# A change to a kernel

A Trainium2 kernel in raw Bass. Each change is traced through the code before it is run; then its result is given, and at the end why.

## The inputs

From the reference program:

~~~python
D_MODEL = 1024
BATCH = 1
SEQ = 256
DEPTH = 2
BRANCH_W = 512
N_BRANCH = 3
CONV_K = 3
POOL_WINDOWS = (2, 4, 8, 16)
N_POOL_GROUPS = 4
POOL_GROUP_W = BRANCH_W // N_POOL_GROUPS
N_HEADS = 8
N_KV_HEADS = 2
HEAD_DIM = 64
KV_W = N_KV_HEADS * HEAD_DIM
WINDOW = 128
BLOCK = 128
ROPE_THETA = 10000.0
NEG_INF = -1e30
D_FF = 3584
N_EXPERTS = 8
TOP_K = 2
D_FF_EXPERT = 1792
PLE_DIM = 256
EPS = 1e-6
OFF_CONV_C = BRANCH_W
OFF_CONV_U = 2 * BRANCH_W
OFF_POOL = 3 * BRANCH_W
OFF_Q = OFF_POOL + BRANCH_W
OFF_K = OFF_Q + N_HEADS * HEAD_DIM
OFF_V = OFF_K + KV_W
OFF_GATE = OFF_V + KV_W
D_IN = OFF_GATE + N_BRANCH * D_MODEL
kernel_name = 'hybrid_conv_pool_swa_moe_trunk'
_drawn_inputs = setup_inputs
def setup_inputs(seed: int = 0) -> dict:
    key = jax.random.key(seed)
    ks = jax.random.split(key, 24)
    def nrm(k, shape, scale):
        return jax.random.normal(k, shape, jnp.float32) * scale
    def gain(k, shape):
        return 1.0 + 0.01 * jax.random.normal(k, shape, jnp.float32)
    n_dense = (DEPTH + 1) // 2
    n_moe = DEPTH // 2
    return {
        'x': nrm(ks[0], (BATCH, SEQ, D_MODEL), 1.0),
        'p': nrm(ks[1], (DEPTH, BATCH, SEQ, PLE_DIM), 1.0),
        'positions': jnp.broadcast_to(jnp.arange(SEQ, dtype=jnp.int32), (BATCH, SEQ)),
        'norm_mix_g': gain(ks[2], (DEPTH, D_MODEL)),
        'w_in': nrm(ks[3], (DEPTH, D_MODEL, D_IN), D_MODEL ** -0.5),
        'conv_w': nrm(ks[4], (DEPTH, CONV_K, BRANCH_W), CONV_K ** -0.5),
        'pool_w': nrm(ks[5], (DEPTH, N_POOL_GROUPS, POOL_GROUP_W, POOL_GROUP_W), POOL_GROUP_W ** -0.5),
        'pool_scale': 1.0 + 0.1 * jax.random.normal(ks[6], (DEPTH, BRANCH_W), jnp.float32),
        'attn_sinks': nrm(ks[7], (DEPTH, N_HEADS), 1.0),
        'w_branch': nrm(ks[8], (DEPTH, N_BRANCH, BRANCH_W, D_MODEL), BRANCH_W ** -0.5),
        'w_out': nrm(ks[9], (DEPTH, D_MODEL, D_MODEL), D_MODEL ** -0.5),
        'norm_ffn_g': gain(ks[10], (DEPTH, D_MODEL)),
        'ffn_w_gu': nrm(ks[11], (n_dense, D_MODEL, 2 * D_FF), D_MODEL ** -0.5),
        'ffn_w_down': nrm(ks[12], (n_dense, D_FF, D_MODEL), D_FF ** -0.5),
        'moe_router': nrm(ks[13], (n_moe, D_MODEL, N_EXPERTS), D_MODEL ** -0.5),
        'moe_w_gu': nrm(ks[14], (n_moe, N_EXPERTS, D_MODEL, 2 * D_FF_EXPERT), D_MODEL ** -0.5),
        'moe_w_down': nrm(ks[15], (n_moe, N_EXPERTS, D_FF_EXPERT, D_MODEL), D_FF_EXPERT ** -0.5),
        'norm_ple_g': gain(ks[16], (DEPTH, D_MODEL)),
        'ple_w_proj': nrm(ks[17], (DEPTH, PLE_DIM, D_MODEL), PLE_DIM ** -0.5),
        'ple_w_gate': nrm(ks[18], (DEPTH, D_MODEL, D_MODEL), D_MODEL ** -0.5),
        'final_norm_g': gain(ks[19], (D_MODEL,)),
    }
def setup_inputs(seed=0):
    import zlib
    import numpy as np
    out = dict(_drawn_inputs(seed))
    spreads = {}
    factors = {'norm_mix_g': 2.716,
     'attn_sinks': 19.205,
     'norm_ffn_g': 13.046,
     'norm_ple_g': 200.0,
     'final_norm_g': 182.558,
     'p': 3.937,
     'ple_w_proj': 3.944,
     'ple_w_gate': 5.795}
    for name, (base, spread) in spreads.items():
        noise = np.random.default_rng([zlib.crc32(name.encode()), seed]).standard_normal(out[name].shape)
        drawn = base * np.exp(spread * noise) if base else spread * noise
        out[name] = __import__('jax').numpy.asarray(drawn.astype(out[name].dtype))
    for name, factor in factors.items():
        out[name] = (out[name] * factor).astype(out[name].dtype)
    return out
~~~

## The kernel

This version passes the check below. Parts that the changes do not touch are left out, as marked.

~~~python
from contextlib import ExitStack
import numpy as np
import concourse.bass as bass
from concourse import mybir
F32 = mybir.dt.float32
F32R = mybir.dt.float32r
I32 = mybir.dt.int32
U32 = mybir.dt.uint32
ALU = mybir.AluOpType
ACT = mybir.ActivationFunctionType
AX = mybir.AxisListType
P = 128
D = 1024
SEQ = 256
NB = SEQ // P
KD = D // P
DEPTH = 2
BW = 512
CH = BW // P
HEADS, KV_HEADS, HD = 8, 2, 64
HALF = HD // 2
D_FF = 3584
EXPERTS = 8
D_FFE = 1792
PLE = 256
EPS = 1e-6
NEG = -1e30
OFF_POOL, OFF_Q, OFF_K, OFF_GATE = 1536, 2048, 2560, 2816
RAW, SPLIT = 7, 3
TILE = 2048
BODY_F = 7
BODY_TILES = 3 * BODY_F
MIX, ATT, ATT_OUT = 2, 1, 11
PROJ_BANKS = [(0, 2), (0, 4)]
SCATTER_BANKS = (2, 0)
T_CHAN = 3
T_GATE = T_CHAN + 8
T_OUT = T_GATE + 18
FFN_BODIES = [D_FF // (256 * BODY_F), EXPERTS]
T_FFN = [T_OUT + 4, T_OUT + 5]
T_PROJ = [T_FFN[0] + BODY_TILES * FFN_BODIES[0], T_OUT + 4]
T_PLE = [T_PROJ[0] + 1, T_FFN[1] + BODY_TILES * FFN_BODIES[1]]
LAYER_T0 = [0, T_PLE[0] + 4]
N_TILES = LAYER_T0[1] + T_PLE[1] + 4
def swiglu_blocks(moe, kind, f):
    if moe:
        return (0,) if kind == "" else ()
    if f:
        return (0, 1) if kind == "" else ()
    return {"a": (), "b": (0,), "": (1,)}[kind]
# ... lines 51 to 72 left out
def turn_order(n):
    if n % 4 == 1:
        return [(b, half) for half in range(2) for b in range(NB)]
    return [(b, half) for b in range(NB) for half in range(2)]
def turn_bank(blk, half):
    return (6, 4)[half] + blk
def trunk(nc, x, p, positions, norm_mix_g, w_in, conv_w, pool_w, pool_scale, attn_sinks, w_branch,
# ... lines 80 to 82 left out
    with ctx:
        def sb(name, shape, dt=F32):
            return ctx.enter_context(nc.sbuf_tensor(name, shape, dt))
        def sem(name):
            return ctx.enter_context(nc.semaphore(name))
        raw = sb("raw", [P, RAW, TILE])
        split = sb("split", [P, SPLIT, 2, TILE], F32R)
        X = sb("X", [P, NB, D])
        Y = sb("Y", [P, NB, D])
        M = sb("M", [P, NB, D])
        g_row = sb("g_row", [P, D])
        hT = sb("hT", [P, 2, KD, SEQ], F32R)
# ... lines 95 to 110 left out
        router_sb = sb("router_sb", [P, KD, EXPERTS])
# ... lines 112 to 145 left out
        G = sb("G", [P, NB, P], F32R)
        GT = sb("GT", [P, SEQ], F32R)
# ... lines 148 to 165 left out
        ps = ctx.enter_context(nc.psum_tensor("ps", [P, 8, 512], F32))
        landed = [sem(f"landed{i}") for i in range(RAW)]
        hi_ready, lo_ready, tile_used = sem("hi_ready"), sem("lo_ready"), sem("tile_used")
# ... lines 169 to 171 left out
        pos_in, small_in, g_in = sem("pos_in"), sem("small_in"), sem("g_in")
# ... lines 173 to 178 left out
        turned, hT_hi, hT_lo = sem("turned"), sem("hT_hi"), sem("hT_lo")
        p_turned, pT_hi, pT_lo = sem("p_turned"), sem("pT_hi"), sem("pT_lo")
# ... lines 181 to 184 left out
        conv_v, pool_step, rcount_ready = sem("conv_v"), sem("pool_step"), sem("rcount_ready")
# ... lines 186 to 220 left out
        STREAMS = {1: (landed, hi_ready, lo_ready, tile_used),
                   2: (landed2, hi_ready2, lo_ready2, tile_used2)}
        def slot(t, s, n):
            return split[:, t % SPLIT, s, :].rearrange("p (k n) -> p k n", n=n)
        def raw_slot(t, n):
            return raw[:, t % RAW, :].rearrange("p (k n) -> p k n", n=n)
        def wait_product(eng, b, last, signal, n, t, i=0, per=0, stream=1):
            if b == last:
                eng.wait_ge(STREAMS[stream][3], t + 1 + i * per)
            else:
                eng.wait_ge(signal, n)
        def wait_half(eng, b, nh, signal, n0, t, i=0, per=0):
            if (b, nh) == (NB - 1, 1):
                eng.wait_ge(tile_used, t + 1 + i * per)
            else:
                eng.wait_ge(signal, n0 + 2 * b + nh + 1)
        def cols(nh):
            return slice(nh * 512, (nh + 1) * 512)
        def scores_of(u):
            return sc[:, :] if u % 3 == 2 else tmp[:, u % 3 * 512:(u % 3 + 1) * 512]
        def halves(a):
            return a.rearrange("p (h n) -> p h n", h=2)
        def two_banks(b0):
            return ps[:, b0:b0 + 2, :]
        block = ctx.enter_context(nc.Block())
        @block.sync
        def _(sp):
            def fetch(t, parts, i=0, per=0, stream=1):
                land, _, lo, _ = STREAMS[stream]
                if t >= RAW:
                    sp.wait_ge(lo, t - RAW + 1 + i * per)
                for dst, src in parts:
                    sp.dma_start(dst, src).then_inc(land[t % RAW], 32 // len(parts))
            def rows(w, k0, nk, c0, n):
                return w[k0 * P:(k0 + nk) * P, c0:c0 + n].rearrange("(k p) n -> p k n", p=P)
# ... lines 256 to 273 left out
            def experts(stream, t0):
                with sp.Fori(0, EXPERTS) as e:
                    gu = moe_w_gu[0, bass.ds(e, 1)].rearrange("e k n -> (e k) n")
                    dn = moe_w_down[0, bass.ds(e, 1)].rearrange("e k n -> (e k) n")
                    ffn(stream, t0, gu, dn, D_FFE, 0, e)
            for b in range(NB):
                sp.dma_start(X[:, b, :], x[0, b * P:(b + 1) * P, :]).then_inc(x_in[b], 16)
            for l in range(DEPTH):
# ... lines 282 to 304 left out
                if l:
# ... lines 306 to 308 left out
                    with sp.If(more > 0):
                        sp.wait_ge(lo_ready, u)
                        for land in landed2:
                            sp.sem_inc(land, 32 * (BODY_TILES // RAW))
# ... lines 313 to 323 left out
        def on_all(row):
            return row.broadcast_to([P, row.shape[-1]])
        @block.gpsimd
        def _(pool):
# ... lines 328 to 347 left out
            pool.wait_ge(consts, 9)
            def layer_loads(l):
                if l:
                    pool.wait_ge(mixed_done, l)
                    pool.wait_ge(pool_lo, 2 * l)
                    pool.wait_ge(conv_lo, 2 * l)
                    pool.wait_ge(probs, 6 * l)
                pool.dma_start(poolw_sb[:, :, :], pool_w[l].rearrange("g c d -> c g d")).then_inc(small_in, 16)
                for k in range(3):
                    pool.dma_start(convw_sb[:, :, k], conv_w[l, k].rearrange("(c p) -> p c", p=P),
                                   allow_slow_non_contiguous=True
                                   ).then_inc(small_in, 16)
                pool.dma_start(pscale_sb[:, :], pool_scale[l].rearrange("(c p) -> p c", p=P),
                               allow_slow_non_contiguous=True
                               ).then_inc(small_in, 16)
                pool.dma_start(sinks_sb[:, :], on_all(attn_sinks[l:l + 1, :])).then_inc(small_in, 16)
            def rms(n):
                for b in range(NB):
                    pool.wait_ge(ms_ready, 2 * (NB * n + b + 1))
                    pool.tensor_scalar(rstd[:, b:b + 1], ms[:, b, 0:1], ms[:, b, 1:2], EPS, ALU.add, ALU.add
                                       ).then_inc(ms_plus, 1)
                    pool.wait_ge(ms_plus, NB * n + b + 1)
                    pool.tensor_tensor(rstd[:, b:b + 1], rstd[:, b:b + 1], power[:, :], ALU.pow
                                       ).then_inc(rstd_ready, 1)
                if n + 1 < len(gains):
                    pool.wait_ge(y_ready, 2 * NB * (n + 1))
                    pool.dma_start(g_row[:, :], on_all(gains[n + 1])).then_inc(g_in, 16)
            def pooling(l):
                step = CH * (CH + 1) // 2 + 2 * CH
                n = l * step
                def chain(ins, n):
                    ins.then_inc(pool_step, 1)
                    pool.wait_ge(pool_step, n)
                pool.wait_ge(conv_v, 2 * (l + 1))
                for g in range(CH):
                    pool.wait_ge(chan_out, 2 * l + g // 2 + 1)
                    if g:
                        pool.wait_ge(pooled_ready, CH * l + g)
                    src, w = upool[:, g, :], 1
                    for k in range(g + 1):
                        dst = wsum[:, k % 2, :]
                        n += 1
                        chain(pool.tensor_tensor(dst[:, 16:], src[:, 16:], src[:, 16 - w:16 - w + SEQ], ALU.add), n)
                        src, w = dst, 2 * w
                    n += 1
                    chain(pool.tensor_scalar(wsum[:, (g + 1) % 2, 16:], src[:, 16:], 1.0 / w, None, ALU.mult), n)
                    n += 1
                    mean = wsum[:, (g + 1) % 2, :]
                    chain(pool.tensor_tensor(mean[:, 16:15 + w], src[:, 16:15 + w], rcount[:, 0:w - 1],
                                             ALU.mult), n)
                    pool.tensor_tensor(pooled[:, g, :], mean[:, 16:], upool[:, g, 16:], ALU.subtract
                                       ).then_inc(pooled_ready, 1)
            layer_loads(0)
            pool.wait_ge(rcount_ready, 1)
            pool.dma_start(router_sb[:, :, :],
                           moe_router[0].rearrange("(k p) e -> p k e", p=P)).then_inc(small_in, 16)
            for l in range(DEPTH):
                for n in range(3):
                    if l and n == 2:
                        pool.wait_ge(logit_done, NB)
                        pool.memset(ye[:, :, :].bitcast(U32), 0).then_inc(ye_lo[1], 2)
                        pool.memset(GT[:, :].bitcast(U32), 0).then_inc(gT_ready[1], 1)
                    if n == 1:
                        pooling(l)
                    rms(3 * l + n)
                    if l == 0 and n == 1:
                        layer_loads(1)
                        pool.wait_ge(pooled_ready, CH)
                        pool.dma_start(p_sb, p[1, 0].rearrange("(b p) n -> p b n", p=P)).then_inc(p_in[1], 16)
            rms(6)
        @block.scalar
        def _(act):
            def split_hi(t, i=0, per=0, stream=1):
                land, hi, _, used = STREAMS[stream]
                visits = BODY_TILES // RAW if per else 0
                act.wait_ge(land[t % RAW], 32 * (t // RAW + 1) + i * (32 * visits))
                if t >= SPLIT:
                    act.wait_ge(used, t - SPLIT + 1 + i * per)
                act.activation(split[:, t % SPLIT, 0, :], raw[:, t % RAW, :], ACT.Copy).then_inc(hi, 1)
            def turn_hi(n, places=None):
                for at, (b, half) in enumerate(turn_order(n)):
                    if places is None or at in places:
                        act.wait_ge(turned, 4 * n + at + 1)
                        act.activation(hT[:, 0, 4 * half:4 * half + 4, b * P:(b + 1) * P],
                                       ps[:, turn_bank(b, half), :].rearrange("p (k n) -> p k n", k=4),
                                       ACT.Copy).then_inc(hT_hi, 1)
            def mean_square(b, nh, ready, count):
                act.wait_ge(ready, count)
                act.activation(Y[:, b, cols(nh)], X[:, b, cols(nh)], ACT.Square, scale=D ** -0.5,
                               accum_out=ms[:, b, nh:nh + 1]).then_inc(ms_ready, 1)
            def yn_hi_of(b):
                act.wait_ge(y_ready, 2 * (NB * 4 + b + 1))
                act.activation(yn[:, 0, b], Y[:, b, :], ACT.Copy).then_inc(yn_hi, 1)
            def proj_out_of(l, b):
                wait_half(act, b, 1, proj_done, 3 * l, LAYER_T0[l] + T_PROJ[l])
                act.activation(halves(M[:, b, :]), two_banks(PROJ_BANKS[l][b]), ACT.Copy
                               ).then_inc(proj_out, 1)
            def p_hi(l, bank):
                act.wait_ge(p_turned, l + 1)
                act.activation(pT[:, 0], ps[:, bank, :].rearrange("p (k n) -> p k n", k=2), ACT.Copy
                               ).then_inc(pT_hi, 1)
            def softmax_exp(l, u):
                nh, n = (4, P) if u < 2 else (2, SEQ)
                h0 = 4 * u if u < 2 else 2 * (u - 2)
                act.wait_ge(masked, 6 * l + u + 1)
                for h in range(nh):
                    s = scores_of(u)[:, h * n:(h + 1) * n]
                    act.activation(s, s, ACT.Exp, bias=nmx[:, u % 2, h:h + 1],
                                   accum_out=den[:, u % 2, h:h + 1])
                act.activation(esk[:, u % 2, 0:nh], esk[:, u % 2, 0:nh], ACT.Exp).then_inc(exped, 1)
            def body(s, nb, moe, t0, i, last_split):
# ... lines 459 to 461 left out
                for step, kind, f in body_schedule(moe):
# ... lines 463 to 480 left out
                    elif step == "gather":
                        gather_hi(s, 2 + i * 2)
                    elif step == "close" and moe:
                        act.wait_ge(STREAMS[stream][3], t0 + BODY_TILES + i * BODY_TILES)
                        act.wait_ge(ws_ready[s], 1 + i)
# ... lines 486 to 488 left out
            def gather_hi(s, n):
                for half in range(2):
                    act.wait_ge(gathered[s], n + half + 1)
                    act.activation(xe[:, 0, 4 * half:4 * half + 4, :],
                                   ps[:, 2 + half, :].rearrange("p (k n) -> p k n", k=4), ACT.Copy
                                   ).then_inc(xe_hi[s], 1)
            def experts(s, t0):
                gather_hi(s, 0)
                if s == 2:
                    act.wait_ge(tile_used, LAYER_T0[1] + T_PLE[1])
                    act.sem_inc(hi_ready2, BODY_TILES)
                    for t in range(2):
                        split_hi(BODY_TILES + t, stream=2)
                with act.Fori(0, EXPERTS - 1) as e:
                    body(s, 1, True, t0, e, 2)
                body(s, 1, True, t0, EXPERTS - 1, 0)
            act.dma_start(pos_i[:, :], positions[0].rearrange("(b p) -> p b", p=P),
                          allow_slow_non_contiguous=True).then_inc(pos_in, 16)
            act.dma_start(freq[:, :], on_all(inv_freq)).then_inc(pos_in, 16)
            act.dma_start(g_row[:, :], on_all(gains[0])).then_inc(g_first, 16)
            act.dma_start(p_sb, p[0, 0].rearrange("(b p) n -> p b n", p=P)).then_inc(p_in[0], 16)
            for b in range(NB):
                for nh in range(2):
                    mean_square(b, nh, x_in[b], 16)
            p_hi(0, 0)
            turn_hi(0)
            split_hi(0)
            act.wait_ge(rope_ang, 1)
            act.activation(sin2[:, :, 1, :], ang[:, 0], ACT.Sin).then_inc(rope_ready, 1)
            act.activation(sin2[:, :, 0, :], ang[:, 0], ACT.Sin, scale=-1.0).then_inc(rope_ready, 1)
            act.activation(cos1[:, :, :], ang[:, 1], ACT.Sin).then_inc(rope_ready, 1)
            split_hi(1)
            for l in range(DEPTH):
                t0 = LAYER_T0[l]
                for j in range(T_CHAN):
                    split_hi(t0 + j + 2)
                for b in range(NB):
                    wait_product(act, b, NB - 1, kv_done, l + 1, t0 + 2)
                    act.activation(v_sb[:, b, :], ps[:, b, P:2 * P], ACT.Copy).then_inc(v_ready, 1)
                for j in range(8):
                    split_hi(t0 + T_CHAN + j + 2)
                    if j < 2:
                        act.wait_ge(tile_used, t0 + T_CHAN + j + 1)
                        act.activation(c_sb[:, 2 * j:2 * j + 2, :],
                                       ps[:, 2 + j, :].rearrange("p (c n) -> p c n", c=2), ACT.Copy
                                       ).then_inc(c_copied, 1)
                    if j in (4, 5):
                        act.wait_ge(conv_y, 2 * l + j - 3)
                        act.activation(brv[:, 0, 2 * (j - 4):2 * (j - 4) + 2, :], ctmp, ACT.Copy
# ... lines 538 to 544 left out
                    if j in (6, 7):
                        act.wait_ge(tile_used, t0 + T_CHAN + j + 1)
                        act.activation(upool[:, 2 * (j - 6):2 * (j - 6) + 2, 16:],
                                       ps[:, j - 2, :].rearrange("p (c n) -> p c n", c=2), ACT.Copy
                                       ).then_inc(chan_out, 1)
                for c in range(6):
                    for step in range(3):
                        split_hi(t0 + T_GATE + 3 * c + step + 2)
                        at = 3 * c + step
                        if 0 <= at - ATT - 2 < 6:
# ... lines 555 to 576 left out
                if l == 0:
                    act.activation(router_split[:, :, 0], router_sb[:, :, :], ACT.Copy).then_inc(router_hi, 1)
                turn_hi(4 * l + 1)
                for i in range(3):
# ... lines 581 to 645 left out
        def _(dve):
            done = [0]
            def chain(ins):
                done[0] += 1
                ins.then_inc(dve_step, 1)
                dve.wait_ge(dve_step, done[0])
            def split_lo(t, i=0, per=0, stream=1):
                _, hi, lo, _ = STREAMS[stream]
                dve.wait_ge(hi, t + 1 + i * per)
                dve.tensor_tensor(split[:, t % SPLIT, 1, :], raw[:, t % RAW, :],
                                  split[:, t % SPLIT, 0, :].bitcast(F32), ALU.subtract).then_inc(lo, 1)
            def norm(n, b):
                if n:
                    dve.wait_ge(g_in, 16 * n)
                else:
                    dve.wait_ge(g_first, 16)
                dve.wait_ge(rstd_ready, NB * n + b + 1)
                for nh in range(2):
                    dve.scalar_tensor_tensor(out=Y[:, b, cols(nh)], in0=X[:, b, cols(nh)],
                                             scalar=rstd[:, b:b + 1], in1=g_row[:, cols(nh)],
                                             op0=ALU.mult, op1=ALU.mult).then_inc(y_ready, 1)
            def turn_lo(n, places=None):
                for at, (b, half) in enumerate(turn_order(n)):
                    if places is None or at in places:
                        dve.wait_ge(hT_hi, 4 * n + at + 1)
                        ks = slice(4 * half, 4 * half + 4)
                        dve.tensor_tensor(hT[:, 1, ks, b * P:(b + 1) * P],
                                          ps[:, turn_bank(b, half), :].rearrange("p (k n) -> p k n", k=4),
                                          hT[:, 0, ks, b * P:(b + 1) * P].bitcast(F32), ALU.subtract
                                          ).then_inc(hT_lo, 1)
            def yn_lo_of(b):
                dve.wait_ge(yn_hi, b + 1)
                dve.tensor_tensor(yn[:, 1, b], Y[:, b, :], yn[:, 0, b].bitcast(F32), ALU.subtract
                                  ).then_inc(yn_lo, 1)
            def p_lo(l, bank):
                dve.wait_ge(pT_hi, l + 1)
                dve.tensor_tensor(pT[:, 1], ps[:, bank, :].rearrange("p (k n) -> p k n", k=2),
                                  pT[:, 0].bitcast(F32), ALU.subtract).then_inc(pT_lo, 1)
            def add_half_to_x(b, nh, bank, signal):
                dve.tensor_tensor(X[:, b, cols(nh)], ps[:, bank, :], X[:, b, cols(nh)], ALU.add
                                  ).then_inc(signal, 1)
            def add_to_x(b, b0, signal):
                dve.tensor_tensor(halves(X[:, b, :]), two_banks(b0), halves(X[:, b, :]), ALU.add
                                  ).then_inc(signal, 1)
# ... lines 690 to 706 left out
            def take_probs(l, u):
                dve.wait_ge(pr_turned, 6 * l + u + 1)
                dve.tensor_copy(prT[:, :, :], ps[:, 7, :].rearrange("p (c n) -> p c n", c=4)
                                ).then_inc(prT_ready, 1)
# ... lines 711 to 727 left out
            def scale_probs(l, u):
                nh = 4 if u < 2 else 2
                dve.wait_ge(exped, 6 * l + u + 1)
                chain(dve.tensor_tensor(rden[:, 0:nh], den[:, u % 2, 0:nh], esk[:, u % 2, 0:nh], ALU.add))
                chain(dve.reciprocal(rden[:, 0:nh], rden[:, 0:nh]))
                s3 = scores_of(u).rearrange("p (h n) -> p h n", h=nh)
                for h in range(nh):
                    ins = dve.tensor_scalar(s3[:, h, :], s3[:, h, :], rden[:, h:h + 1], None, ALU.mult)
                ins.then_inc(probs, 1)
            def build_g(s, col, signal):
                for b in range(NB):
                    ins = dve.tensor_scalar(G[:, b, :], slot_row[:, :], rank[:, b, bass.ds(col, 1)], None,
                                            ALU.is_equal)
                ins.then_inc(signal, 1)
            def gather_lo(s, n):
                for half in range(2):
                    dve.wait_ge(xe_hi[s], n + half + 1)
                    ks = slice(4 * half, 4 * half + 4)
                    dve.tensor_tensor(xe[:, 1, ks, :], ps[:, 2 + half, :].rearrange("p (k n) -> p k n", k=4),
                                      xe[:, 0, ks, :].bitcast(F32), ALU.subtract).then_inc(xe_lo[s], 1)
# ... lines 748 to 788 left out
            def experts(s, t0):
                dve.sem_inc(x_ffn[s], 1)
                if s == 2:
# ... lines 792 to 796 left out
                    for t in range(2):
                        split_lo(BODY_TILES + t, stream=2)
                with dve.Fori(0, EXPERTS - 1) as e:
                    body(s, 1, True, t0, e, 2)
# ... lines 801 to 804 left out
            PI = float(np.pi)
            def parts(value, bits, count):
                got = []
                for _ in range(count):
                    e = int(np.floor(np.log2(abs(value))))
                    q = 2.0 ** (e - bits + 1)
                    got.append(float(np.floor(value / q) * q))
                    value -= got[-1]
                return got
            dve.wait_ge(pos_in, 32)
            chain(dve.tensor_copy(pos_f[:, :], pos_i[:, :]))
            for b in range(NB):
                ins = dve.tensor_scalar(ang[:, 0, b, :], freq[:, :], pos_f[:, b:b + 1], None, ALU.mult)
            chain(ins)
            for period, bits, count in ((4096 * 2 * PI, 7, 6), (2 * PI, 11, 4)):
                chain(dve.tensor_scalar(turns[:, 0], ang[:, 0], 1.0 / period, 12582912.0, ALU.mult, ALU.add))
                chain(dve.tensor_scalar(turns[:, 0], turns[:, 0], -12582912.0, None, ALU.add))
                for part in parts(period, bits, count):
                    chain(dve.scalar_tensor_tensor(out=ang[:, 0], in0=turns[:, 0], scalar=-part, in1=ang[:, 0],
                                                   op0=ALU.mult, op1=ALU.add))
            chain(dve.tensor_scalar(ang[:, 1], ang[:, 0], PI / 2, None, ALU.add))
            chain(dve.tensor_scalar(turns[:, 1], ang[:, 1], PI, -2 * PI, ALU.is_gt, ALU.mult))
            chain(dve.tensor_tensor(ang[:, 1], ang[:, 1], turns[:, 1], ALU.add))
            dve.tensor_scalar(ang[:, :, :, :], ang[:, :, :, :], 3.1415925, -3.1415925, ALU.min, ALU.max
                              ).then_inc(rope_ang, 1)
            dve.wait_ge(consts, 9)
            chain(dve.tensor_scalar(rcount[:, :], slot_row[:, 0:16], 1.0, None, ALU.add))
            dve.reciprocal(rcount[:, :], rcount[:, :]).then_inc(rcount_ready, 1)
            for b in range(NB):
                norm(0, b)
            p_lo(0, 0)
            turn_lo(0)
            split_lo(0)
            split_lo(1)
            for l in range(DEPTH):
                t0 = LAYER_T0[l]
                for j in range(2):
                    split_lo(t0 + j + 2)
                if l == 0:
                    dve.wait_ge(rope_ready, 3)
                for b in range(NB):
                    wait_product(dve, b, NB - 1, q_done, l + 1, t0 + 1)
                    rotate(ps[:, 4 + b, :], [q_rot[:, b, :].rearrange("p (h d) -> p h d", h=HEADS)], HEADS, b, 4 * l + b)
                split_lo(t0 + 4)
                for b in range(NB):
                    wait_product(dve, b, NB - 1, kv_done, l + 1, t0 + 2)
                    dve.wait_ge(v_ready, NB * l + b + 1)
                    rotate(ps[:, b, 0:P], [kdup[:, b, :, c, :] for c in range(2)], KV_HEADS, b,
                           4 * l + NB + b)
                chain(dve.memset(vpad[:, :, 0:2], 0.0))
                for j in range(8):
                    split_lo(t0 + T_CHAN + j + 2)
                    cs = slice(2 * (j % 2), 2 * (j % 2) + 2)
                    if j in (2, 3):
                        dve.wait_ge(tile_used, t0 + T_CHAN + j + 1)
                        dve.wait_ge(c_copied, 2 * l + j - 1)
                        dve.tensor_tensor(vpad[:, cs, 2:], ps[:, 4 + j, :].rearrange(
                            "p (c n) -> p c n", c=2), c_sb[:, cs, :], ALU.mult).then_inc(conv_v, 1)
                    if j in (4, 5):
                        dve.wait_ge(small_in, 16 + 96 * (l + 1))
                        dve.wait_ge(conv_v, 2 * l + j - 3)
                        for c in range(2):
# ... lines 867 to 869 left out
                            for k in (1, 2):
                                chain(dve.scalar_tensor_tensor(
                                    out=cacc[:, c, :], in0=vpad[:, ch, k:k + SEQ],
                                    scalar=convw_sb[:, ch, k:k + 1], in1=cacc[:, c, :],
                                    op0=ALU.mult, op1=ALU.add))
                        dve.wait_ge(tile_used, t0 + T_CHAN + j + 1)
                        dve.tensor_tensor(ctmp, ps[:, j - 2, :].rearrange("p (c n) -> p c n", c=2), cacc,
                                          ALU.mult).then_inc(conv_y, 1)
# ... lines 878 to 1037 left out
        def _(pe):
            def product(dst, lh, rh, start, stop):
                pe.matmul(dst, lh[0], rh[0], start=start, stop=False)
                pe.matmul(dst, lh[0], rh[1], start=False, stop=False)
                return pe.matmul(dst, lh[1], rh[0], start=False, stop=stop)
            def pair(buf, *index):
                return [buf[(slice(None), s) + index] for s in range(2)]
            def tile_pair(t, n, k, cols):
                return [slot(t, s, n)[:, k, cols] for s in range(2)]
            def turn(n, src, ready, places=None):
                for at, (b, half) in enumerate(turn_order(n)):
                    if places is None or at in places:
                        pe.wait_ge(*ready(b, half))
                        for k in range(4):
                            ins = pe.transpose(ps[:, turn_bank(b, half), k * P:(k + 1) * P],
                                               src[:, b, (4 * half + k) * P:(4 * half + k + 1) * P],
                                               ident[:, :])
                        ins.then_inc(turned, 1)
            def y_of(n):
                return lambda b, half: (y_ready, 2 * (NB * n + b) + half + 1)
            def turn_p(l, bank):
                pe.wait_ge(p_in[l], 16)
                for k in range(2):
                    for b in range(NB):
                        ins = pe.transpose(ps[:, bank, k * SEQ + b * P:k * SEQ + (b + 1) * P],
                                           p_sb[:, b, k * P:(k + 1) * P], ident[:, :])
                ins.then_inc(p_turned, 1)
            def tokens(b):
                return slice(b * P, (b + 1) * P)
            def wide(t, tiles, n_tiles, lhs, banks, ready, done=None, between=None):
                for b in range(NB):
                    for condition in ready(b):
                        pe.wait_ge(*condition)
                    for i in tiles:
                        if b == 0:
                            pe.wait_ge(lo_ready, t + i + 1)
                        for nh in range(2):
                            for k in range(2):
# ... lines 1076 to 1082 left out
                        if b == NB - 1:
                            ins.then_inc(tile_used, 1)
            def att_scores(l, u):
                b = 0 if u < 2 else 1
# ... lines 1087 to 1098 left out
            def att_turn(l, u):
                pe.wait_ge(probs, 6 * l + u + 1)
                if u:
                    pe.wait_ge(prT_ready, 6 * l + u)
                for i in range(4):
                    ins = pe.transpose(ps[:, 7, i * P:(i + 1) * P], scores_of(u)[:, i * P:(i + 1) * P],
                                       ident[:, :])
                ins.then_inc(pr_turned, 1)
# ... lines 1107 to 1124 left out
            def first_chunk(t0, i):
                for b in range(NB):
                    pe.wait_ge(hT_lo, 8 + 2 * (b + 1))
                    for half in range(2):
                        if b == 0:
                            pe.wait_ge(lo_ready, t0 + half + 1 + i * BODY_TILES)
                        for k in range(4):
                            ins = product(ps[:, 4 + b, :], pair(hT, 4 * half + k, tokens(b)),
# ... lines 1133 to 1137 left out
                        if b == NB - 1:
                            ins.then_inc(tile_used, 1)
                    if b == 0:
                        ins.then_inc(gu_done, 1)
            def turn_chunk(s, nb, f, i):
                pe.wait_ge(act_ready[s], nb * (f + 1) + i * (nb * BODY_F))
                for k in range(2):
                    for b in range(nb):
                        ins = pe.transpose(ps[:, 6 + f % 2, (k * nb + b) * P:(k * nb + b + 1) * P],
                                           tmp[:, b * 256 + k * P:b * 256 + (k + 1) * P], ident[:, :])
                ins.then_inc(a_turned[s], 1)
# ... lines 1149 to 1221 left out
            def scatter(s, b, n):
                bank = SCATTER_BANKS[b]
                for nh in range(2):
                    for k in range(2):
                        ins = pe.matmul(ps[:, bank + nh, :], GT[:, tokens(b)], ye[:, k, nh * 512:(nh + 1) * 512],
                                        start=k == 0, stop=k == 1)
                ins.then_inc(scattered[s], 1)
            def gather(s):
                for k in range(KD):
                    for m, (b, part) in enumerate(((0, 0), (0, 1), (1, 0), (1, 1))):
                        ins = pe.matmul(ps[:, 2 + k // 4, k % 4 * P:(k % 4 + 1) * P],
                                        yn[:, part, b, k * P:(k + 1) * P], G[:, b, :],
                                        start=m == 0, stop=m == 3)
                    if k % 4 == 3:
                        ins.then_inc(gathered[s], 1)
            def logits(b):
                pe.wait_ge(hT_lo, 24 + 2 * (b + 1))
                for k in range(KD):
                    for s in range(2):
                        ins = pe.matmul(ps[:, 6, b * 2 * EXPERTS:(b + 1) * 2 * EXPERTS],
                                        hT[:, s, k, tokens(b)],
                                        router_split[:, k].rearrange("p s e -> p (s e)"),
                                        start=k + s == 0, stop=k + s == KD)
                ins.then_inc(logit_done, 1)
            def experts(s, t0):
                pe.wait_ge(g_ready[s], 1)
                if s == 1:
                    pe.wait_ge(yn_lo, NB)
                gather(s)
                with pe.Fori(0, EXPERTS) as e:
                    body(s, 1, True, t0, e)
                pe.wait_ge(ye_lo[s], 2 * (EXPERTS + 1))
                pe.wait_ge(gT_ready[s], EXPERTS + 1)
                pe.wait_ge(xe_lo[s], 2 * (EXPERTS + 1))
                for b in range(NB):
                    scatter(s, b, EXPERTS * NB + b)
            def proj_part(b, nh):
                t = LAYER_T0[1] + T_PROJ[1]
                if b + nh == 0:
                    pe.wait_ge(lo_ready, t + 1)
                    pe.wait_ge(x_out, 4 + 2)
                for k in range(2):
                    ins = product(ps[:, PROJ_BANKS[1][b] + nh, :], pair(pT, k, tokens(b)),
                                  tile_pair(t, D, k, slice(nh * 512, (nh + 1) * 512)), k == 0, k == 1)
                ins.then_inc(tile_used if b and nh else proj_done, 1)
            pe.wait_ge(consts, 9)
            turn_p(0, 0)
            turn(0, Y, y_of(0))
            pe.wait_ge(pT_lo, 1)
            for l in range(DEPTH):
                t0 = LAYER_T0[l]
                for b in range(NB):
                    if l and b:
                        turn(4 * l, Y, y_of(3 * l), (2, 3))
                    pe.wait_ge(hT_lo, 16 * l + 2 * (b + 1))
                    for i in range(2):
                        t = t0 + i
                        if b == 0:
                            pe.wait_ge(lo_ready, t + 1)
                        for k in range(4):
                            ins = product(ps[:, 4 + b, :], pair(hT, 4 * i + k, tokens(b)),
                                          tile_pair(t, 512, k, slice(0, 512)), i + k == 0, i == 1 and k == 3)
                        if b == NB - 1:
                            ins.then_inc(tile_used, 1)
                    if b == 0:
                        ins.then_inc(q_done, 1)
                t = t0 + 2
                pe.wait_ge(lo_ready, t + 1)
                for b in range(NB):
                    for k in range(KD):
                        ins = product(ps[:, b, 0:256], pair(hT, k, tokens(b)),
                                      tile_pair(t, 256, k, slice(0, 256)), k == 0, k == KD - 1)
                    if b == 0:
                        ins.then_inc(kv_done, 1)
                ins.then_inc(tile_used, 1)
                for j, bank in enumerate((2, 3, 6, 7, 2, 3, 4, 5)):
                    t = t0 + T_CHAN + j
                    pe.wait_ge(lo_ready, t + 1)
                    if j in (4, 5):
                        pe.wait_ge(c_copied, 2 * l + j - 3)
                    if j == 6:
                        pe.wait_ge(rot_ready, 4 * (l + 1))
                    for c in range(2):
                        for k in range(KD):
                            ins = product(ps[:, bank, c * SEQ:(c + 1) * SEQ],
                                          tile_pair(t, 256, k, slice(c * P, (c + 1) * P)),
                                          pair(hT, k, slice(0, SEQ)), k == 0, k == KD - 1)
                    ins.then_inc(tile_used, 1)
                    if j == 5:
                        pe.wait_ge(rot_ready, 4 * (l + 1))
# ... lines 1312 to 1325 left out
                for c in range(6):
                    r, nh = c // 2, c % 2
                    for step in range(3):
                        t = t0 + T_GATE + 3 * c + step
                        at = 3 * c + step
                        pe.wait_ge(lo_ready, t + 1)
                        if step < 2:
                            for b in range(NB):
# ... lines 1334 to 1343 left out
                        else:
# ... lines 1345 to 1348 left out
                            for b in range(NB):
# ... lines 1350 to 1355 left out
                                if b == 0:
                                    ins.then_inc(branch_done, 1)
                        ins.then_inc(tile_used, 1)
                        if at == MIX:
                            pe.wait_ge(pooled_ready, CH * (l + 1))
                            pe.wait_ge(small_in, 16 + 96 * (l + 1))
                            pe.wait_ge(conv_y, 2 * (l + 1))
                            for g in range(CH):
# ... lines 1364 to 1413 left out
                if l == 0:
                    pe.wait_ge(pT_lo, 2)
                    turn(4, Y, y_of(3), (0, 1))
_INS = ["x", "p", "positions", "norm_mix_g", "w_in", "conv_w", "pool_w", "pool_scale", "attn_sinks",
        "w_branch", "w_out", "norm_ffn_g", "ffn_w_gu", "ffn_w_down", "moe_router", "moe_w_gu",
        "moe_w_down", "norm_ple_g", "ple_w_proj", "ple_w_gate", "final_norm_g"]
def kernel(**inputs):
# ... lines 1421 to 1426 left out
    args = [nc.dram_tensor(f"{n}_dram", a.shape, mybir.dt.from_np(a.dtype), kind="ExternalInput").ap()
            for n, a in arrays.items()]
    out = nc.dram_tensor("out_dram", (1, SEQ, D), F32, kind="ExternalOutput").ap()
# ... lines 1430 to 1433 left out
~~~

## The check

Each version is built for the chip and then run in the instruction-level simulator with its race detector on. The run must end, and the outputs must be finite and agree with the reference within bounds. A version can fail by a data race, a semaphore race, a deadlock, NaN or inf, wrong values, a read of memory that it has not written, or a refusal by the build. The simulator fills memory that was never written with NaN and refuses most reads of bytes that still belong to an earlier tile.

## Change 1, to the kernel above

~~~diff
--- before.py
+++ after.py
@@ -369,6 +369,10 @@
                     pool.wait_ge(ms_plus, NB * n + b + 1)
                     pool.tensor_tensor(rstd[:, b:b + 1], rstd[:, b:b + 1], power[:, :], ALU.pow
                                        ).then_inc(rstd_ready, 1)
+                if n == 0:
+                    layer_loads(0)
+                    pool.dma_start(router_sb[:, :, :],
+                                   moe_router[0].rearrange("(k p) e -> p k e", p=P)).then_inc(small_in, 16)
                 if n + 1 < len(gains):
                     pool.wait_ge(y_ready, 2 * NB * (n + 1))
                     pool.dma_start(g_row[:, :], on_all(gains[n + 1])).then_inc(g_in, 16)
@@ -378,6 +382,7 @@
                 def chain(ins, n):
                     ins.then_inc(pool_step, 1)
                     pool.wait_ge(pool_step, n)
+                pool.wait_ge(rcount_ready, 1)
                 pool.wait_ge(conv_v, 2 * (l + 1))
                 for g in range(CH):
                     pool.wait_ge(chan_out, 2 * l + g // 2 + 1)
@@ -397,10 +402,6 @@
                                              ALU.mult), n)
                     pool.tensor_tensor(pooled[:, g, :], mean[:, 16:], upool[:, g, 16:], ALU.subtract
                                        ).then_inc(pooled_ready, 1)
-            layer_loads(0)
-            pool.wait_ge(rcount_ready, 1)
-            pool.dma_start(router_sb[:, :, :],
-                           moe_router[0].rearrange("(k p) e -> p k e", p=P)).then_inc(small_in, 16)
             for l in range(DEPTH):
                 for n in range(3):
                     if l and n == 2:
@@ -510,18 +511,19 @@
             for b in range(NB):
                 for nh in range(2):
                     mean_square(b, nh, x_in[b], 16)
-            p_hi(0, 0)
+            split_hi(0)
             turn_hi(0)
-            split_hi(0)
+            split_hi(1)
             act.wait_ge(rope_ang, 1)
             act.activation(sin2[:, :, 1, :], ang[:, 0], ACT.Sin).then_inc(rope_ready, 1)
             act.activation(sin2[:, :, 0, :], ang[:, 0], ACT.Sin, scale=-1.0).then_inc(rope_ready, 1)
             act.activation(cos1[:, :, :], ang[:, 1], ACT.Sin).then_inc(rope_ready, 1)
-            split_hi(1)
             for l in range(DEPTH):
                 t0 = LAYER_T0[l]
                 for j in range(T_CHAN):
                     split_hi(t0 + j + 2)
+                    if l == 0 and j == 0:
+                        p_hi(0, 0)
                 for b in range(NB):
                     wait_product(act, b, NB - 1, kv_done, l + 1, t0 + 2)
                     act.activation(v_sb[:, b, :], ps[:, b, P:2 * P], ACT.Copy).then_inc(v_ready, 1)
@@ -816,12 +818,19 @@
             for b in range(NB):
                 ins = dve.tensor_scalar(ang[:, 0, b, :], freq[:, :], pos_f[:, b:b + 1], None, ALU.mult)
             chain(ins)
-            for period, bits, count in ((4096 * 2 * PI, 7, 6), (2 * PI, 11, 4)):
+            def take_off(period, bits, count):
                 chain(dve.tensor_scalar(turns[:, 0], ang[:, 0], 1.0 / period, 12582912.0, ALU.mult, ALU.add))
                 chain(dve.tensor_scalar(turns[:, 0], turns[:, 0], -12582912.0, None, ALU.add))
                 for part in parts(period, bits, count):
                     chain(dve.scalar_tensor_tensor(out=ang[:, 0], in0=turns[:, 0], scalar=-part, in1=ang[:, 0],
                                                    op0=ALU.mult, op1=ALU.add))
+            take_off(4096 * 2 * PI, 7, 6)
+            for b in range(NB):
+                norm(0, b)
+            turn_lo(0, (0, 1))
+            split_lo(0)
+            turn_lo(0, (2, 3))
+            take_off(2 * PI, 11, 4)
             chain(dve.tensor_scalar(ang[:, 1], ang[:, 0], PI / 2, None, ALU.add))
             chain(dve.tensor_scalar(turns[:, 1], ang[:, 1], PI, -2 * PI, ALU.is_gt, ALU.mult))
             chain(dve.tensor_tensor(ang[:, 1], ang[:, 1], turns[:, 1], ALU.add))
@@ -830,16 +839,13 @@
             dve.wait_ge(consts, 9)
             chain(dve.tensor_scalar(rcount[:, :], slot_row[:, 0:16], 1.0, None, ALU.add))
             dve.reciprocal(rcount[:, :], rcount[:, :]).then_inc(rcount_ready, 1)
-            for b in range(NB):
-                norm(0, b)
-            p_lo(0, 0)
-            turn_lo(0)
-            split_lo(0)
             split_lo(1)
             for l in range(DEPTH):
                 t0 = LAYER_T0[l]
-                for j in range(2):
-                    split_lo(t0 + j + 2)
+                split_lo(t0 + 2)
+                if l == 0:
+                    p_lo(0, 0)
+                split_lo(t0 + 3)
                 if l == 0:
                     dve.wait_ge(rope_ready, 3)
                 for b in range(NB):
@@ -1265,26 +1271,25 @@
                                   tile_pair(t, D, k, slice(nh * 512, (nh + 1) * 512)), k == 0, k == 1)
                 ins.then_inc(tile_used if b and nh else proj_done, 1)
             pe.wait_ge(consts, 9)
-            turn_p(0, 0)
             turn(0, Y, y_of(0))
-            pe.wait_ge(pT_lo, 1)
             for l in range(DEPTH):
                 t0 = LAYER_T0[l]
-                for b in range(NB):
-                    if l and b:
+                for b, i in ((0, 0), (0, 1), (1, 0), (1, 1)) if l else ((0, 0), (1, 0), (0, 1), (1, 1)):
+                    if l and (b, i) == (1, 0):
                         turn(4 * l, Y, y_of(3 * l), (2, 3))
-                    pe.wait_ge(hT_lo, 16 * l + 2 * (b + 1))
-                    for i in range(2):
-                        t = t0 + i
-                        if b == 0:
-                            pe.wait_ge(lo_ready, t + 1)
-                        for k in range(4):
-                            ins = product(ps[:, 4 + b, :], pair(hT, 4 * i + k, tokens(b)),
-                                          tile_pair(t, 512, k, slice(0, 512)), i + k == 0, i == 1 and k == 3)
-                        if b == NB - 1:
-                            ins.then_inc(tile_used, 1)
+                    pe.wait_ge(hT_lo, 16 * l + 2 * b + i + 1)
                     if b == 0:
+                        pe.wait_ge(lo_ready, t0 + i + 1)
+                    for k in range(4):
+                        ins = product(ps[:, 4 + b, :], pair(hT, 4 * i + k, tokens(b)),
+                                      tile_pair(t0 + i, 512, k, slice(0, 512)), i + k == 0, i == 1 and k == 3)
+                    if b == NB - 1:
+                        ins.then_inc(tile_used, 1)
+                    elif i == 1:
                         ins.then_inc(q_done, 1)
+                if l == 0:
+                    turn_p(0, 0)
+                    pe.wait_ge(pT_lo, 1)
                 t = t0 + 2
                 pe.wait_ge(lo_ready, t + 1)
                 for b in range(NB):
~~~

### Trace

**1. The diff in order.**
- Pool, `rms`: at `n == 0`, `layer_loads(0)` and the router DMA move to after the `rstd` work (`poolw_sb`, `convw_sb`, `pscale_sb`, `sinks_sb`, `router_sb`, `small_in`).
- Pool, `pooling`: gains `wait_ge(rcount_ready, 1)`. The old block before the layer loop goes, with that wait.
- Scalar prologue: `split_hi(0)`, `turn_hi(0)`, `split_hi(1)`, then the sines. `p_hi(0, 0)` moves to after `split_hi(2)` in layer 0 (PSUM bank 0, `pT`, `pT_hi`).
- Vector prologue: the rope reduction becomes `take_off`. Between its two calls come `norm(0, b)`, `turn_lo(0, (0, 1))`, `split_lo(0)` and `turn_lo(0, (2, 3))`.
- Vector layer loop: `p_lo(0, 0)` sits between `split_lo(2)` and `split_lo(3)`.
- Tensor engine: the q product walks (b, i) pairs, in layer 0 as (0,0), (1,0), (0,1), (1,1). Its wait becomes `hT_lo >= 16*l + 2*b + i + 1` (banks 4 and 5, `tile_used`, `q_done`). `turn_p(0, 0)` and the `pT_lo` wait move to after it.

**2. Pool loads.** Does any `small_in` count change? `layer_loads(0)` issues 1 + 3 + 1 + 1 = 6 DMAs, which is 96, and the router adds 16, making 112. The waits ask for `16 + 96 * (l + 1)`, which is 112 at l = 0. The next increments come from `layer_loads(1)` after `rms(1)`, giving 208, which matches l = 1. `rms(0)` is the first call in the layer loop, so each load is still issued once. The counts close.

**3. `rcount`.** Its reader is `rcount[:, 0:w - 1]` in `pooling`. The new wait heads `pooling`, and the writer is `dve.reciprocal(...).then_inc(rcount_ready, 1)`. The removed wait has its replacement, so this closes.

**4. Rope reduction.** Does moving the norms between the `take_off` calls break the chain on `ang`? Each op in `take_off` goes through `chain`, which waits for its own completion, so the first call has finished before `norm`. The inserted ops write `Y`, `hT` and `split`. `ang` and `turns` are next touched by the second call, and the period and bits arguments are the same. The storage declarations are left out; no printed line shows these buffers shared. `Y` is safe to write after `rstd_ready`, because Pool's `ms_ready` wait covers the Scalar writes of the squares into it.

**5. Is there a cycle in the new prologue?** Scalar does the mean squares; Pool raises `rstd_ready`; Vector's `norm` raises `y_ready`; the tensor engine turns four blocks. Scalar's `split_hi(0)` needs only `landed[0]`, then `turn_hi` follows `turned`. Vector follows `hT_hi` 1 and 2, then `hi_ready` 1, then `hT_hi` 3 and 4. Scalar's `split_hi(1)` precedes its `rope_ang` wait, and `rope_ang` depends on no sine.

For p, the q products need `lo_ready` 2, from `split_lo(1)`. After them `turn_p` raises `p_turned`; Scalar is at `p_hi` after `split_hi(2)`, which needs no `tile_used`. Vector is at `p_lo` after `split_lo(2)`. `split_hi(3)` waits for `tile_used` 1, raised in the q product. Nothing waits in a circle.

**6. Bank 0 for p.** `turn_p` writes bank 0, Scalar and Vector read it, and the tensor engine waits for `pT_lo` 1 before the kv product starts `ps[:, 0, 0:256]`. That wait closes bank 0. `p_sb` is a view whose storage is left out; its read now ends before `p_lo`, hence before Vector's first `rotate`.

**7. q product, counters.** `tile_used` rises once at (1,0) for tile 0 and once at (1,1) for tile 1. `q_done` rises at (0,1), the last product of b = 0. Vector's b = 0 waits on `q_done` and b = 1 on `tile_used` 2. Interleaving two accumulation groups is harmless here because they lie in different banks, 4 and 5; the Trainium skill's PSUM page confines the `first_mm` clear to one bank. The counters agree.

**8. q product, what the banks held before.** `turn_order(0)` is (0,0), (0,1), (1,0), (1,1), and `turn_bank` is `(6, 4)[half] + blk`:
- at 0, block (0,0): bank 6
- at 1, block (0,1): bank 4
- at 2, block (1,0): bank 7
- at 3, block (1,1): bank 5

Scalar's `turn_hi` and Vector's `turn_lo` each read these banks. The q product writes `ps[:, 4 + b, :]`, so b = 0 overwrites bank 4 and b = 1 overwrites bank 5. The old wait `2 * (b + 1)` gave 2 for b = 0 and 4 for b = 1, so both halves had been read before either bank was overwritten.

**9. Pair (0,0), layer 0.** The wait is now `hT_lo >= 1`, which covers at 0 only. Is bank 4 still being read by at 1? There is also `lo_ready >= 1`, raised by `split_lo(0)`, which Vector issues after `turn_lo(0, (0, 1))`. The Trainium skill's PSUM page states that Vector's queue is strict FIFO, so the subtraction at 1 precedes `split_lo(0)`. Scalar's read at 1 precedes it through `hT_hi` 2. Bank 4 is protected indirectly.

**10. Pair (1,0), layer 0.** The wait is `2*1 + 0 + 1 = 3`. With b = 1 there is no `lo_ready` wait, and the one already passed is 1. The first matmul then runs with `start=True` into `ps[:, 5, :]`. Is at 3 finished with bank 5? Vector's code is:
- at 2: `wait_ge(hT_hi, 3)`, read bank 7, raise `hT_lo` to 3
- at 3: `wait_ge(hT_hi, 4)`, read bank 5, raise `hT_lo` to 4

The value 3 is raised before the bank 5 read. `split_lo(0)` lies before at 2, so `lo_ready` 1 says nothing about at 3. Scalar's `turn_hi` read of bank 5 is no better covered: its completion is signalled by `hT_hi` 4, which the tensor engine does not wait for, directly or through `hT_lo` 3. Program order on the tensor engine places only the (0,0) products between, and those wait for nothing later. `hT_lo >= 4` is first asked at (1,1), two pairs too late.

So the matmul write of bank 5 and the reads of bank 5 by Vector and Scalar are unordered, on the same bytes and all partitions. In time the (0,0) products may usually let Vector finish, so values could come out right, but no semaphore orders them. The PSUM page calls for guarding by bank across engines.

**11. Layer 1.** (1,0) waits for 16 + 3 = 19, while at 3 of `turn(4, ...)` raises 20. Bank 5 is again unprotected by that wait. For (0,0) at 17, the Vector order around `split_lo(t0)` is left out, so it stays open and is not needed.

**12. Weighing.** Loads, counters, the p path and the wait graph close. The fault met first is layer 0, pair (1,0): the tensor engine starts bank 5 after `hT_lo` 3 while the transposed block (1,1) in that bank is released only by `hT_lo` 4. The missing order exists on every schedule, and the race detector is on. Wrong values would need the matmul to write bank 5 before those reads have finished. The forecast is a data race on PSUM bank 5.

Verdict before the run: it fails with a data race (chance of passing: 4 in 100).

### Result

The version failed with a data race.

~~~text
PsumBankConflict: PSUM bank conflict (core 0): PE WRITE(ps) and the earlier Activation READ(ps) both use PSUM bank 5, partitions 0-31, and nothing orders them: the earlier instruction is Activation instruction #13 and engine PE is only synchronized with Activation instructions through #12.
Prior Instruction I-1217 : ACT Activation wait:S[turned]>=4 out=[dt.float32r@hT_set+1152:[[4096, 128], [256, 4], [1, 128]]] in=[dt.float32@ps_set+2560:[[4096, 128], [1, 512]], 0, 1, 0] func=ActivationFunctionType.Copy  update:S[hT_hi]++1
Current Instruction I-4349 :  PE Matmult wait:S[hT_lo]>=3 out=[dt.float32@ps_set+2560:[[4096, 128], [1, 512]]] in=[dt.float32r@split_set:[[12288, 128], [1, 512]], dt.float32r@hT_set+128:[[4096, 128], [1, 128]]] start_tensor_calc=True stop_tensor_calc=False tile_size=(128, 128) tile_position=(0, 0) 
~~~

## Trying a fix

Step 10 found this fault: I-4349 is the (1,0) matmul into bank 5 after `hT_lo` 3, and I-1217, Activation instruction #13, is `turn_hi`'s last read there. Step 11 names the layer 1 twin. Both need `16 * l + 2 * (b + 1)`.

~~~diff
--- before.py
+++ after.py
@@ -1278,5 +1278,5 @@
                     if l and (b, i) == (1, 0):
                         turn(4 * l, Y, y_of(3 * l), (2, 3))
-                    pe.wait_ge(hT_lo, 16 * l + 2 * b + i + 1)
+                    pe.wait_ge(hT_lo, 16 * l + 2 * (b + 1))
                     if b == 0:
                         pe.wait_ge(lo_ready, t0 + i + 1)
~~~

Layer 0 now waits for 2 before bank 4 and 4 before bank 5, so both readers have finished; layer 1 gets 18 and 20, the kernel's former counts. Vector reaches `hT_lo` 4 without any q product, so no cycle arises, and the pair order stays. The remaining risk is a hidden fault in left-out storage, such as `pT` or `turns` sharing bytes with a buffer whose order the change moved. Chance of passing: 88 in 100.

The patched version passed the check.

The pass confirms that 4 before (1,0) orders bank 5 against both readers; it was not run on a chip. The patch cures the fault. It gives up starting (1,0) while block (1,1) is still being read, and in layer 1 the wait for 17 before (0,0); the pair order and the moved p and rope work stay. Layer 1's 18 and 20 ran in the same line, not alone. No printed place is left to mend. The forecast's risk from `pT` or `turns` was a guess at left-out storage.

## Why change 1 failed

The deciding rule comes from the Trainium skill's PSUM page: engines must be kept apart by bank × quadrant, and an overlap raises `PSUM_COLLISION` and corrupts reads. In layer 0 the first kernel waited for `2 * (b + 1)`, so 4 before any q product into bank 5; that one count released both the inputs and the bank. On a chip an overlap raises that error and can return wrong data, and even a late read would find q sums where the transpose was. How often it would strike was not run.

The trace in hindsight. The forecast was right, and step 10 decided it, with the Scalar read named beside the Vector read. Step 9's indirect protection of bank 4, `hT_lo` 1 plus `lo_ready` 1, drew no report before pair (1,0); that settles nothing about a chip, and the patched version asks 2 there anyway. Step 11's second fault was not reached by the failing run; the patched version asks 20 there, and 18 for (0,0), so it has neither. Step 11's (0,0) case was left open on left-out lines, and step 4 rested partly on left-out storage declarations. Step 10's remark that the products "may usually let Vector finish" is a guess, not run.

To carry over. When a semaphore wait is loosened so that a product can start on half of its inputs, check also which reads of the destination PSUM bank the old count released. Here the inputs were ready at 3, but bank 5 was free only at 4.
